# A change to a kernel

A Trainium2 kernel in Tile. Each change is traced through the code before it is run; then its result is given, and at the end why.

## The inputs

From the reference program:

~~~python
D_MODEL = 1024
BATCH = 1
SEQ = 256
DEPTH = 1
GRID_W = 64
CTX_LEN = 256
HEAD_DIM = 64
N_Q_HEADS = 8
N_KV_HEADS = 2
Q_GROUP = N_Q_HEADS // N_KV_HEADS
ATT_Q_W = N_Q_HEADS * HEAD_DIM
ATT_KV_W = N_KV_HEADS * HEAD_DIM
Q_BLOCK = 128
ROPE_THETA = 10000.0
ROPE_AXIS_DIM = HEAD_DIM // 2
HY_W = D_MODEL // 4
HY_ORDER = 2
HY_SHORT = 3
HY_BANDS = 16
HY_EMB = 2 * HY_BANDS + 1
HY_FFN = 64
HY_DECAY_TARGET = 1e-2
HY_DECAY_SHORT_PCT = 0.3
HY_DECAY_LONG_PCT = 1.5
FN_GROUPS = 4
FN_GROUP_W = D_MODEL // 16
FN_W = FN_GROUPS * FN_GROUP_W
MIX_W = ATT_Q_W + HY_W + FN_W
N_BRANCH = 3
OFF_Q = 0
OFF_K = OFF_Q + ATT_Q_W
OFF_V = OFF_K + ATT_KV_W
OFF_HY = OFF_V + ATT_KV_W
OFF_FN = OFF_HY + (HY_ORDER + 1) * HY_W
OFF_GATE = OFF_FN + FN_W
IN_W = OFF_GATE + N_BRANCH * D_MODEL
N_EXPERTS = 16
EXPERT_FF = 2 * D_MODEL
CAPACITY_FACTOR = 2
EPS = 1e-6
DEPTH_2 = 2
RWKV_WIDTH = D_MODEL // 4
RWKV_HEADS = RWKV_WIDTH // HEAD_DIM
RWKV_DECAY_LORA = 64
RWKV_ICLR_LORA = 64
MLA_V = 64
def setup_inputs(seed=0):
    out = dict(first_inputs(seed))
    for name, value in second_inputs(seed + 1).items():
        if name != "x":
            out[name + "_2"] = value
    return out
def setup_inputs(seed=0):
    import zlib
    import numpy as np
    out = dict(_drawn_inputs(seed))
    spreads = {}
    factors = {'ctx': 3.986,
     'norm1_g': 5.975,
     'norm2_g': 6.934,
     'q_gain': 8.0,
     'k_gain': 8.0,
     'hy_short_b': 7.852,
     'hy_f_b1': 6.227,
     'hy_f_b2': 5.088,
     'hy_f_freq': 8.0,
     'rwkv_w_up_2': 8.0,
     'rwkv_a_up_2': 3.103,
     'rwkv_k_k_2': 5.522,
     'rwkv_k_a_2': 5.595,
     'rwkv_ln_g_2': 8.0,
     'rwkv_ln_b_2': 8.0,
     'mla_q_norm_g_2': 8.0,
     'mla_kv_norm_g_2': 8.0,
     'ret_gn_g_2': 7.663}
    for name, (base, spread) in spreads.items():
        noise = np.random.default_rng([zlib.crc32(name.encode()), seed]).standard_normal(out[name].shape)
        drawn = base * np.exp(spread * noise) if base else spread * noise
        out[name] = jnp.asarray(drawn.astype(out[name].dtype))
    for name, factor in factors.items():
        out[name] = (out[name] * factor).astype(out[name].dtype)
    return out
~~~

## The kernel

This version passes the check below. Parts that the changes do not touch are left out, as marked.

~~~python
import math
from contextlib import ExitStack
import numpy as np
import concourse.bass as bass
import concourse.tile as tile
from concourse import mybir
from concourse._compat import with_exitstack
F32 = mybir.dt.float32
F32R = mybir.dt.float32r
I32 = mybir.dt.int32
AF = mybir.ActivationFunctionType
OP = mybir.AluOpType
AX = mybir.AxisListType
PSUM = bass.MemoryType.PSUM
# ... lines 15 to 47 left out
    same = i[:, None] // 16 == i[None, :] // 16
# ... lines 49 to 93 left out
    row = np.repeat(np.arange(4, dtype=f4), 64)
# ... lines 95 to 125 left out
        return self.pool.tile(shape, dt, tag=self.tag, name=name, bufs=self.bufs)
def _setup(ctx, tc, I):
    K = Ctx()
    nc = tc.nc
    K.tc, K.nc, K.I = tc, nc, I
    K.const = ctx.enter_context(tc.tile_pool(name="const", bufs=1))
    K.wp = ctx.enter_context(tc.tile_pool(name="w", bufs=3))
    K.keep = ctx.enter_context(tc.tile_pool(name="keep", bufs=1))
    K.cols = ctx.enter_context(tc.tile_pool(name="cols", bufs=1))
    K.ps = ctx.enter_context(tc.tile_pool(name="ps", bufs=1, space=PSUM))
    K.flip = 0
    cg = K.const.tile([128, _CG.shape[1]], F32, name="cg")
    nc.sync.dma_start(out=cg, in_=I["cg"])
    K.cg = cg
    K.cz = None
# ... lines 141 to 144 left out
    K.G = G
    K.ident = G("ident")
    K.eps = lambda i: cg[:, _OFFG["eps"][0] + i:_OFFG["eps"][0] + i + 1]
    def psum(shape, name="ps"):
        return K.ps.tile(shape, F32, tag="ps", name=name, bufs=2)
    K.psum = psum
    def psuma(shape, name="pa"):
        return K.ps.tile(shape, F32, tag="pa", name=name, bufs=2)
    K.psuma = psuma
    K.dense = 0
    def psumd(shape, name="pd", own=None):
        if own is None:
            own, K.dense = K.dense % 4 == 3, K.dense + 1
        return K.ps.tile(shape, F32, tag="pr" if own else "pd", name=name, bufs=1 if own else 3)
    K.psumd = psumd
    K.psumc = lambda shape, name="pc": psumd(shape, name, False)
    K.psumr = lambda shape, name="pr": psumd(shape, name, True)
    def mm(out, lhsT, rhs, start=True, stop=True, **kw):
        nc.tensor.matmul(out=out, lhsT=lhsT, rhs=rhs, start=start, stop=stop, **kw)
    K.mm = mm
# ... lines 165 to 168 left out
    K.mm3 = mm3
    def tr(out, in_, k=128):
        nc.tensor.transpose(out=out, in_=in_, identity=K.ident[0:k, 0:k])
    K.tr = tr
    K.rings = [(K.wp, 3)]
    K.turn = 0
# ... lines 175 to 184 left out
    K.wload = wload
# ... lines 186 to 191 left out
    K.split_w = split_w
# ... lines 193 to 195 left out
    K.split_to = split_to
    return K
def _ring(K, es, name, n):
    K.rings.append((es.enter_context(K.tc.tile_pool(name=name, bufs=n)), n))
    K.turn = 0
    es.callback(K.rings.pop)
def _sin(K, pool, out, ang, shape, cosine=False):
# ... lines 203 to 214 left out
def _gemv(K, pool, w, bcol, cs, who, out, plus=None, psum=None):
    nc = K.nc
    psum = psum or K.psum
    ps = psum([128, 512], "gemv")
# ... lines 219 to 239 left out
    K.nc.gpsimd.dma_start(out=t, in_=c.rearrange("(u n) -> u n", u=1).to_broadcast([128, 1024]))
    K.nc.scalar.activation(out=t, in_=t, func=AF.Silu)
    return t
def _gemv_by_vector(K, w, bcol, row, out, plus=False):
# ... lines 244 to 256 left out
    def __init__(self, K, tmp, x, zero=None, scale=None, psum=None):
        self.K, self.tmp, self.x, self.zero, self.scale, self.n = K, tmp, x, zero, scale, 0
        self.ps = (psum or K.psum)([128, 64], "stat")
    def add(self, kk):
        K = self.K
        q = self.tmp.tile([128, 256], F32, name="sqx")
        K.nc.scalar.activation(out=q, in_=self.x[:, kk, :], func=AF.Square, bias=0.0 if self.zero is None else self.zero,
                               scale=1.0 if self.scale is None else self.scale[:, kk:kk + 1])
# ... lines 265 to 269 left out
        K = self.K
        r = pool.tile([128, 64], F32, tag="rstd", name="rstd", bufs=1)
        K.nc.scalar.activation(out=r, in_=self.ps, func=AF.Sqrt, bias=K.eps(0))
        K.nc.vector.reciprocal(out=r, in_=r)
        return _spread(K, r)
    def by_token(self, pool):
        K = self.K
        m = pool.tile([128, 64], F32, name="mean")
        K.nc.scalar.activation(out=m, in_=self.ps, func=AF.Copy)
        ps = K.psum([128, 2], "means")
# ... lines 280 to 282 left out
        K.nc.scalar.activation(out=r, in_=ps, func=AF.Sqrt, bias=K.eps(0))
        K.nc.vector.reciprocal(out=r, in_=r)
        return r
def _spread(K, r):
    ps = K.psum([128, 256], "rstds")
    for g in range(4):
        K.mm(ps[:, 64 * g:64 * g + 64], K.G("s16")[:, 2 * g:2 * g + 1].to_broadcast([128, 128]), r, skip_group_check=True)
    return ps
def _stat(K, pool, x, tmp=None):
# ... lines 292 to 297 left out
    K.nc.scalar.activation(out=z, in_=after, func=AF.Sqrt, scale=0.0)
    return z
def _modulated(K, pool, x, r, sc, sh, hi, lo, ks):
    nc = K.nc
    for kk in ks:
        t = pool.tile([128, 256], F32, tag="mod", name="mod", bufs=4)
        nc.vector.scalar_tensor_tensor(out=t, in0=x[:, kk, :], scalar=sc[:, kk:kk + 1], in1=r, op0=OP.mult, op1=OP.mult)
        nc.scalar.activation(out=hi[:, kk, :], in_=t, func=AF.Identity, bias=sh[:, kk:kk + 1])
        nc.vector.scalar_tensor_tensor(out=lo[:, kk, :], in0=t, scalar=sh[:, kk:kk + 1], in1=hi[:, kk, :].bitcast(F32), op0=OP.add, op1=OP.subtract)
def _dense(K, w, order, hi, lo, each, cut=1024):
    po = [K.psumd([128, 2, 256], "do") for _ in range(4)]
# ... lines 309 to 323 left out
def _add_gated(K, x, g, stat=None):
# ... lines 325 to 332 left out
    if K.dbg and name in K.dbg:
        K.nc.sync.dma_start(out=K.dbg[name], in_=ap)
# ... lines 335 to 342 left out
        ps = K.psum([128, 2, 256], "bc")
# ... lines 344 to 350 left out
def _phase_a(K, x, cs2, md, colv, wr, es_b):
    nc, tc, I = K.nc, K.tc, K.I
    with ExitStack() as es8:
        K.sp = es8.enter_context(tc.tile_pool(name="split", bufs=3, side="right"))
        p8 = es8.enter_context(tc.tile_pool(name="p8", bufs=1, side="right"))
        b8 = lambda name, dt=F32, shape=(128, 8, 256): p8.tile(list(shape), dt, tag="b8", name=name, bufs=8)
        o_hi, o_lo = _mixer_parts(K, x, cs2, colv, md, wr, p8, b8)
        _ring(K, es_b, "w2", 10)
        return _project(K, x, o_hi, o_lo, md, wr, b8("sqr"))
def _mixer_parts(K, x, cs2, colv, md, wr, p8, b8):
    nc, tc, I, G = K.nc, K.tc, K.I, K.G
    with ExitStack() as es:
        pl = es.enter_context(tc.tile_pool(name="pl", bufs=1))
        _ring(K, es, "w1", 1)
        es_a = es.enter_context(ExitStack())
        pa = es_a.enter_context(tc.tile_pool(name="pa", bufs=1))
        b2 = lambda name, shape=(128, 2, 256): pa.tile(list(shape), F32, tag="b2", name=name, bufs=4)
        b4 = lambda name, shape: pl.tile(list(shape), F32, tag="b4", name=name, bufs=1)
        p4 = lambda name, shape: pl.tile(list(shape), F32, tag="p4", name=name, bufs=3)
# ... lines 370 to 385 left out
        xt = b8("xt", shape=(128, 2, 1024))
# ... lines 387 to 389 left out
        cx = b8("cx", shape=(128, 2, 1024))
# ... lines 391 to 414 left out
        nc.gpsimd.dma_start(out=hb, in_=I["hy_bias"][0].rearrange("(u o) c -> u (o c)", u=1).to_broadcast([128, 512]))
        gains = pa.tile([128, 2, 64], F32, name="gains")
        nc.gpsimd.dma_start(out=gains[:, 0, :], in_=I["q_gain"].to_broadcast([128, 64]))
        nc.gpsimd.dma_start(out=gains[:, 1, :], in_=I["k_gain"].to_broadcast([128, 64]))
# ... lines 419 to 421 left out
        rxc = p4("rxc", (128, 2, 256))
        rx, rc_ = rxc[:, 0, :], rxc[:, 1, :]
        xc = b8("xc")
        ps = K.psuma([64, 256], "hf1")
# ... lines 426 to 431 left out
        ps = K.psuma([64, 256], "hf2")
# ... lines 433 to 442 left out
        hw = b8("hw", shape=(128, 2, 1024))
        win = A("win", 2)
        for t in range(2):
            for d in range(2):
                ps = K.psuma([128, 2, 256], "hf3")
                K.mm(ps.rearrange("p a b -> p (a b)"), h2[:, t * 128:(t + 1) * 128], fw3[:, d * 512:(d + 1) * 512])
                nc.vector.tensor_tensor(out=hw[:, t, d * 512:(d + 1) * 512].rearrange("p (o c) -> p o c", o=2), in0=ps,
                                        in1=win[:, t:t + 1, :].to_broadcast([128, 2, 256]), op=OP.mult)
        nc.vector.memset(hw[0:1, 0, 512:1024], 0.0)
        ab = b8("ab", shape=(128, 2, 1024))
        nc.scalar.activation(out=ab, in_=hw, func=AF.Abs)
        _gemv(K, t2, wm[:, 0:1024], cv[:, 32:40], cs, 2, shc, psum=K.psumd)
        ps = K.psuma([128, 128], "hsum")
# ... lines 456 to 461 left out
        ps = K.psuma([128, 512], "hinv")
        for g in range(4):
            K.mm(ps[:, g * 128:(g + 1) * 128], G("s16")[:, 2 * g:2 * g + 1].to_broadcast([128, 128]), rq, skip_group_check=True)
        rn = b2("rn", (128, 512))
        nc.scalar.activation(out=rn, in_=ps, func=AF.Copy)
        pq = b8("pqf", shape=(128, 2, 2, 512))
# ... lines 468 to 474 left out
        for f in range(2):
            ps = K.psuma([128, 512], "S1p")
# ... lines 477 to 480 left out
            ps = K.psuma([128, 512], "S2p")
# ... lines 482 to 485 left out
        ps = K.psuma([128, 512], "S3p")
# ... lines 487 to 492 left out
        hh = b8("hh", F32R)
        hl = b8("hl", F32R)
        ch = b8("ch", F32R)
        cl = b8("cl", F32R)
        pq_ = [K.psumd([128, 512], "pq") for _ in range(2)]
        pkv = [K.psumd([128, 2, 256], "pkv") for _ in range(2)]
        for i in range(4):
# ... lines 500 to 502 left out
            for a in range(2):
                kk = 2 * i + a
                wh, wl = K.split_w(w[:, a, :], [128, 768])
                for t in range(2):
                    tk = slice(t * 128, (t + 1) * 128)
# ... lines 508 to 510 left out
                    l = (ch[:, kk, tk], cl[:, kk, tk])
                    K.mm3(pkv[t][:, 1, :], l, (wh[:, 512:768], wl[:, 512:768]), start=False, stop=(kk == 7), skip_group_check=True)
        nc.sync.dma_start(out=ca[:, na:], in_=I["ca"][:, na:])
        qk = b8("qk", shape=(128, 2, 12, 64))
        va = pl.tile([128, 4, 128], F32, name="va")
        for t in range(2):
            nc.scalar.activation(out=qk[:, t, 0:8, :].rearrange("p a b -> p (a b)"), in_=pq_[t], func=AF.Copy)
            nc.scalar.activation(out=qk[:, t, 8:10, :].rearrange("p a b -> p (a b)"), in_=pkv[t][:, 0, 0:128], func=AF.Copy)
            nc.scalar.activation(out=va[:, t, :], in_=pkv[t][:, 0, 128:256], func=AF.Copy)
            nc.scalar.activation(out=qk[:, t, 10:12, :].rearrange("p a b -> p (a b)"), in_=pkv[t][:, 1, 0:128], func=AF.Copy)
            nc.vector.tensor_copy(out=va[:, 2 + t, :], in_=pkv[t][:, 1, 128:256])
# ... lines 522 to 534 stand in the diff
                    pe = pl.tile([128, 512], F32, tag="pe", name="pe", bufs=2)
                    nc.scalar.activation(out=pe, in_=ps, func=AF.Exp, scale=0.125, bias=mx[:, 0:1], accum_out=mx[:, 1:2])
                    nc.vector.reciprocal(out=mx[:, 1:2], in_=mx[:, 1:2])
                    nc.scalar.activation(out=pe, in_=pe, func=AF.Copy, scale=mx[:, 1:2])
                    pt = K.psuma([128, 4, 128], "pt")
                    for j in range(4):
                        K.tr(pt[:, j, :], pe[:, j * 128:(j + 1) * 128])
                    nc.scalar.activation(out=pT[:, :, t * 128:(t + 1) * 128], in_=pt, func=AF.Copy)
            po = K.psuma([128, 256], "po")
            g = hp // 2
            for j in range(4):
                for i in range(2):
                    K.mm(po[64 * i:64 * i + 64, :], va[:, j, g * 64:(g + 1) * 64], pts[i][:, j, :], start=(j == 0), stop=(j == 3),
                         skip_group_check=True)
            K.split_to(o_hi[:, hp, :], o_lo[:, hp, :], po)
        def vec(i, to, plus=None, psum=None):
            _gemv(K, t2, wm[:, i * 1024:(i + 1) * 1024], cv[:, 32 + 8 * i:40 + 8 * i], cs, 1, md[:, to:to + 1, :], plus, psum)
        sq = b8("sq", shape=(128, 2, 12, 64))
        ss = pa.tile([128, 2, 12], F32, name="ssq")
        nc.scalar.activation(out=sq, in_=qk, func=AF.Square)
        nc.vector.tensor_reduce(out=ss, in_=sq, axis=AX.X, op=OP.add)
        nc.scalar.activation(out=ss, in_=ss, func=AF.Sqrt, scale=1.0 / 64, bias=K.eps(0))
# ... lines 557 to 565 stand in the diff
            nc.vector.tensor_tensor(out=q3, in0=q3, in1=ss[:, t, :].rearrange("p (h u) -> p h u", u=1).to_broadcast([128, 12, 64]), op=OP.mult)
            nc.vector.tensor_tensor(out=q3[:, 0:8, :], in0=q3[:, 0:8, :], in1=gains[:, 0:1, :].to_broadcast([128, 8, 64]), op=OP.mult)
            nc.vector.tensor_tensor(out=q3[:, 8:12, :], in0=q3[:, 8:12, :], in1=gains[:, 1:2, :].to_broadcast([128, 4, 64]), op=OP.mult)
            uv = q3[:, 0:10, :].rearrange("p h (i two) -> p h i two", two=2)
            u0, u1 = uv[:, :, :, 0], uv[:, :, :, 1]
            cb = rc[:, t:t + 1, :].to_broadcast([128, 10, 32])
            sb = rs[:, t:t + 1, :].to_broadcast([128, 10, 32])
            ro = p4("ro", (128, 10, 64))
            rv = ro.rearrange("p h (i two) -> p h i two", two=2)
            tm = pa.tile([128, 10, 32], F32, tag="rt", name="rt", bufs=1)
            nc.vector.tensor_tensor(out=rv[:, :, :, 0], in0=u0, in1=cb, op=OP.mult)
# ... lines 577 to 580 left out
            nc.vector.tensor_tensor(out=tm, in0=u1, in1=cb, op=OP.mult)
            nc.vector.tensor_tensor(out=rv[:, :, :, 1], in0=rv[:, :, :, 1], in1=tm, op=OP.add)
            for d in range(2):
                nc.vector.tensor_copy(out=kd[:, t, :, d, :], in_=ro[:, 8:10, :])
                nc.vector.tensor_copy(out=kd[:, 2 + t, :, d, :], in_=q3[:, 10:12, :])
            ps = K.psuma([128, 4, 128], "qTp")
            for j in range(4):
                K.tr(ps[:, j, :], ro[:, 2 * j:2 * j + 2, :].rearrange("p a b -> p (a b)"))
            nc.scalar.activation(out=qT[:, :, t * 128:(t + 1) * 128], in_=ps, func=AF.Copy)
        for g in range(2):
# ... lines 591 to 599 stand in the diff
            w = K.wload([128, 2, 768], win_[i * 256:(i + 1) * 256, 768:1536].rearrange("(a p) n -> p a n", p=128))
            for a in range(2):
                kk = 2 * i + a
                wh, wl = K.split_w(w[:, a, :], [128, 768])
                for n in range(6):
                    s = slice(n * 128, (n + 1) * 128)
                    K.mm3(phy[n // 2][:, n % 2, :], (wh[:, s], wl[:, s]), (hh[:, kk, :], hl[:, kk, :]),
                          start=(kk == 0 and n % 2 == 0), stop=(kk == 7), skip_group_check=True)
        pfn = K.psumd([128, 2, 256], "pfn")
        w = K.wload([128, 8, 256], win_[:, 1536:1792].rearrange("(a p) n -> p a n", p=128))
        for i in range(2):
            wh, wl = K.split_w(w[:, 4 * i:4 * i + 4, :], [128, 4, 256])
            for a in range(4):
                kk = 4 * i + a
                for t in range(2):
                    tk = slice(t * 128, (t + 1) * 128)
                    K.mm3(pfn[:, t, :], (hh[:, kk, tk], hl[:, kk, tk]), (wh[:, a, :], wl[:, a, :]),
                          start=(kk == 0 and t == 0), stop=(kk == 7), skip_group_check=True)
        hyT = b8("hyT", shape=(128, 6, 256))
# ... lines 619 to 633 left out
        vec(2, 3, None, K.psuma); nc.vector.tensor_scalar(out=md[:, 3, :], in0=md[:, 3, :], scalar1=0.5, scalar2=None, op0=OP.mult)
# ... lines 635 to 644 left out
        ps = K.psum([128, 2, 256], "fm2")
# ... lines 646 to 653 left out
        def conv_spec(src, o):
            pA = K.psum([128, 2, 256], "cA")
            pB = K.psum([128, 2, 256], "cB")
            for f in range(2):
                for t in range(2):
                    K.mm(pA[:, f, :], fwd[:, t, f * 128:(f + 1) * 128], src[:, t, :], start=(t == 0), stop=(t == 1), skip_group_check=True)
# ... lines 660 to 663 left out
            oc = slice(o * 256, (o + 1) * 256)
# ... lines 665 to 667 left out
            nc.vector.tensor_tensor(out=xa, in0=pA, in1=S1[:, :, oc], op=OP.mult)
            nc.vector.tensor_tensor(out=xb, in0=pA, in1=S2[:, :, oc], op=OP.mult)
# ... lines 670 to 677 left out
        ps = K.psum([128, 2, 256], "y1")
# ... lines 679 to 686 left out
        ps = K.psum([128, 2, 256], "y2")
# ... lines 688 to 697 left out
        def vec_steps(i, to, row):
            yield from _gemv_by_vector(K, I["w_mod_t"][i - 4], cv[:, 32 + 8 * i:40 + 8 * i], row, md[:, to:to + 1, :], i == 4)
            if i == 2:
                nc.vector.tensor_scalar(out=md[:, to, :], in0=md[:, to, :], scalar1=0.5, scalar2=None, op0=OP.mult)
            if i == 4:
                nc.vector.tensor_tensor(out=md[:, to, :], in0=md[:, to, :], in1=cw[:, 32:40], op=OP.mult)
        def asides():
            row = _silu_row(K, b4("crow", (128, 1024)), I["c"][0])
            for i, to in ((4, 1), (5, 2)):
                yield from vec_steps(i, to, row)
# ... lines 708 to 714 left out
        merged = _merge(K, hh, hl, o_hi, o_lo, b8, {2: lambda: (attend(3), roomier()), 1: lambda: None, 0: lambda: None}, aside)
        for _ in aside:
# ... lines 717 to 719 left out
def _merge(K, hh, hl, o_hi, o_lo, b8, after, aside):
    nc, I = K.nc, K.I
    win_ = I["w_in"][0]
    mT = b8("mT")
    def add(br, sg, j, py):
        js = slice(2 * j, 2 * j + 2)
# ... lines 726 to 732 left out
    for br, chunks in ((2, (6, 7)), (1, (4, 5)), (0, (0, 1, 2, 3))):
        pg = [K.psumd([128, 2, 256], "pg") for _ in range(4)]
        for i in range(4):
            w = K.wload([128, 2, 1024], win_[i * 256:(i + 1) * 256, 1792 + br * 1024:2816 + br * 1024].rearrange("(a p) n -> p a n", p=128))
            for a in range(2):
                kk = 2 * i + a
                wh, wl = K.split_w(w[:, a, :], [128, 1024])
                for _ in range(2):
                    next(aside, None)
                for n in range(8):
                    s = slice(n * 128, (n + 1) * 128)
# ... lines 744 to 746 left out
        sg = b8("sg")
        if br == 0:
            hi, lo = b8("m_hi", F32R), b8("m_lo", F32R)
        for j in range(4):
            nc.scalar.activation(out=sg[:, 2 * j:2 * j + 2, :], in_=pg[j], func=AF.Tanh, scale=0.5)
        py = [K.psumd([128, 2, 256], "py") for _ in range(4)]
        for i in range(len(chunks) // 2):
# ... lines 754 to 756 left out
            for step in ([(0, 1)] if last else [(0,), (1,)]):
                ws = [K.split_w(w[:, a, :], [128, 1024]) for a in step]
                for n in range(8):
                    s = slice(n * 128, (n + 1) * 128)
# ... lines 761 to 771 left out
class Router:
    def __init__(self, K, squares, x, wr, md, zero):
        nc = K.nc
        self.K, self.squares, self.x, self.wr, self.zero, self.n = K, squares, x, wr, zero, 0
        ps = K.psum([128, 16], "lgc")
        for kk in range(8):
            K.mm(ps, md[:, 0, kk:kk + 1].to_broadcast([128, 128]), wr[:, kk, :], start=(kk == 0), stop=(kk == 7))
        self.const = K.cols.tile([128, 16], F32, name="lgc")
        nc.vector.tensor_copy(out=self.const, in_=ps)
        nc.vector.tensor_tensor(out=wr, in0=wr, in1=md[:, 1, :].rearrange("p (k u) -> p k u", u=1).to_broadcast([128, 8, 16]), op=OP.mult)
        self.ps = K.psum([48, 256], "lg")
    def add(self, kk):
        K = self.K
        q = self.squares[:, kk, :]
        K.nc.scalar.activation(out=q, in_=self.x[:, kk, :], func=AF.Square, bias=self.zero)
# ... lines 787 to 790 left out
def _routing(K, pa, x, router, md, xg, half, ow):
    nc = K.nc
    both = pa.tile([48, 256], F32, name="lgs")
    nc.vector.tensor_copy(out=both, in_=router.ps)
    pts = {}
    for t in range(2):
        for j in range(2):
            pt = pts[t, j] = K.psumd([128, 4, 128], "xt")
# ... lines 799 to 821 left out
    ps = K.psum([16, 256], "affT")
# ... lines 823 to 826 left out
    for (t, j), pt in pts.items():
        js = slice(j * 512, (j + 1) * 512)
# ... lines 829 to 839 left out
    mk = wk
    nc.vector.tensor_scalar(out=mk, in0=wk, scalar1=0.0, scalar2=None, op0=OP.is_lt)
    po = pa.tile([16, 256], F32, name="pos")
    nc.vector.tensor_tensor_scan(out=po, data0=mk, data1=mk, initial=0.0, op0=OP.add, op1=OP.max)
    nc.vector.tensor_tensor(out=po, in0=po, in1=mk, op=OP.mult)
    ps = K.psum([128, 2, 16], "posT")
# ... lines 846 to 850 left out
    def gather(g, psum):
        es = slice(8 * g, 8 * g + 8)
        io = K.G("iota").rearrange("p (u s) -> p u s", u=1).to_broadcast([128, 8, 32])
        for t in range(2):
            nc.vector.tensor_tensor(out=oh[:, t, es], in0=io, op=OP.is_equal,
                                    in1=pt[:, t, es].rearrange("p (e u) -> p e u", u=1).to_broadcast([128, 8, 32]))
        for j in range(2):
            ps = [psum([128, 2, 256], "xg") for _ in range(2)]
# ... lines 859 to 878 left out
def _phase_b(K, x, md, fg, router, es_b):
    nc, tc, I = K.nc, K.tc, K.I
    with ExitStack() as es:
# ... lines 882 to 897 left out
        with tc.tile_pool(name="pr", bufs=1, side="right") as pr:
# ... lines 899 to 956 left out
        both = pool.tile([128, 64], F32, tag="rstd", name="both", bufs=1)
# ... lines 958 to 961 left out
        both = _spread(K, both)
# ... lines 963 to 980 left out
def _second_setup(K, pa, ss, cs2, invf):
    nc, I, pc = K.nc, K.I, K.cols
    S = Ctx()
    S.col, S.mod = [], []
    for l in range(2):
# ... lines 986 to 995 left out
        ps = K.psum([128, 128], "rows2T")
# ... lines 997 to 1006 left out
        S.mod.append(pc.tile([128, 9, 8], F32, name=f"mod{l}"))
# ... lines 1008 to 1022 left out
    _sin(K, ss, S.cos, ang, [128, 2, 48], cosine=True)
# ... lines 1024 to 1029 left out
    ps = K.psum([128, 2, 128], "rtabT")
# ... lines 1031 to 1049 left out
    def __init__(self, K, pc, x, r, scale, shift, rest=lambda: None):
        self.a = (K, Shared(pc, "t2", NC2), x, r, scale, shift)
        self.rest = rest
        self.hi = pc.tile([128, 8, 256], F32R, tag="b8", name="hh", bufs=2)
        self.lo = pc.tile([128, 8, 256], F32R, tag="b8", name="hl", bufs=2)
# ... lines 1055 to 1062 left out
        K.sp = es.enter_context(tc.tile_pool(name="split2", bufs=3))
# ... lines 1064 to 1066 left out
        row = _silu_row(K, pf.tile([128, 1024], F32, name="crow"), K.I["c_2"][0]) if vs else None
# ... lines 1068 to 1107 left out
        for _ in aside:
# ... lines 1109 to 1111 left out
        rings, K.rings = K.rings, K.rings[1:]
        h = after(st)
        K.rings = rings
# ... lines 1115 to 1132 left out
def _mix(K, pc, x, l, S, h, after):
    nc, tc, I = K.nc, K.tc, K.I
    w_in = I["w_in_2"][l]
    with ExitStack() as es:
        K.sp = es.enter_context(tc.tile_pool(name="split3", bufs=2))
        pm = es.enter_context(tc.tile_pool(name="pm0", bufs=1))
        P = Ctx()
        P.pool = pm
        tag = lambda pool, t, n: lambda name, shape=(128, 2, 256), dt=F32: pool.tile(list(shape), dt, tag=t, name=name, bufs=n)
        P.c2, P.c4, P.c8 = tag(pc, "t2", NC2), tag(pm, "c4", NC4), tag(pm, "c8", 3)
# ... lines 1143 to 1169 left out
        def shift(n0, nf, pz, zp):
            to = lambda n: zs[:, n, :] if n < 7 else zwa[:, n - 7, :]
# ... lines 1172 to 1244 left out
            R.oh = pc.tile([128, 8, 256], F32R, tag="b8", name="oh", bufs=2)
            R.ol = pc.tile([128, 8, 256], F32R, tag="b8", name="ol", bufs=2)
# ... lines 1247 to 1253 left out
def _retention(K, P, l, S, R):
# ... lines 1255 to 1265 left out
    qT = P.m2("rqT")
    kz = P.m4("rkz", (128, 2, 2, 256))
# ... lines 1268 to 1270 left out
        ps = K.psumr([128, 2, 256], "rT")
# ... lines 1272 to 1285 left out
    for hp in range(2):
        es_ = []
        for i in range(2):
            h = 2 * hp + i
# ... lines 1290 to 1295 left out
            for st in range(2):
                K.mm(ps[:, st, :], kz[:, hp, i, st * 128:(st + 1) * 128], qT[:, hp, :], skip_group_check=True)
            nc.vector.scalar_tensor_tensor(out=e, in0=ps, scalar=0.125, in1=e, op0=OP.mult, op1=OP.mult)
            es_.append(e)
            yield
        ps = K.psumr([128, 256], "rpy")
        for st in range(2):
            for i in range(2):
                h = 2 * hp + i
                K.mm(ps[64 * i:64 * i + 64, :], zv[:, st, h * 64:(h + 1) * 64], es_[i][:, st, :], start=(st == 0), stop=(st == 1), skip_group_check=True)
        nc.scalar.activation(out=y[:, hp, :], in_=ps, func=AF.Copy)
# ... lines 1307 to 1316 left out
    ps = psum([128, 512], "mean")
# ... lines 1318 to 1321 left out
    ps = _inverse_norm(K, alloc, K.G("bdm"), sq, psum, K.eps(eps_i))
    nc.vector.tensor_tensor(out=yf, in0=yf, in1=ps, op=OP.mult)
def _inverse_norm(K, alloc, sums, sq, psum, eps=None):
    nc = K.nc
    ps = psum([128, 128], "var")
# ... lines 1327 to 1335 left out
    ps = psum([128, 512], "ivb")
    for g in range(4):
        for h in range(2):
            K.mm(ps[64 * h:64 * h + 64, g * 128:(g + 1) * 128], K.G("s16")[:, 2 * g + h:2 * g + h + 1].to_broadcast([128, 64]), r, skip_group_check=True)
    return ps
def _latent(K, P, l, S, R):
    nc, I = K.nc, K.I
# ... lines 1343 to 1367 left out
    for ks in ((3, 4), (0, 1), (2,)):
        yield
        ps = K.psuma([128, 2, 256], "cT")
# ... lines 1371 to 1380 left out
    ps = K.psuma([128, 2, 128], "kpT")
# ... lines 1382 to 1387 left out
    sc = float(np.float32(96.0 ** -0.5))
    for g in range(2):
        kT = P.m4("kT", (128, 4, 256))
        nc.gpsimd.tensor_copy(out=kT[64:128], in_=kr[64:128].to_broadcast([64, 4, 256]))
        wt = K.wload([128, 2, 512], I["mla_w_ukv_2"][l][:, g * 512:(g + 1) * 512].rearrange("(a p) n -> p a n", p=128))
        ws = [K.split_w(wt[:, a, :], [128, 512]) for a in range(2)]
        pk = [K.psumc([128, 2, 256], "pk") for _ in range(2)]
        for a in range(2):
            for h in range(4):
                hs = slice(h * 128, h * 128 + 64)
# ... lines 1398 to 1403 left out
        for t in range(2):
            tk = slice(t * 128, (t + 1) * 128)
# ... lines 1406 to 1410 left out
        qT = P.m4("qT", (128, 4, 256))
        wt = K.wload([128, 3, 384], I["mla_w_uq_2"][l][:, g * 384:(g + 1) * 384].rearrange("(a p) n -> p a n", p=128))
        pq = [K.psumc([128, 2, 256], "pq") for _ in range(2)]
# ... lines 1414 to 1423 left out
        for j in range(2):
            js = slice(2 * j, 2 * j + 2)
            nc.scalar.activation(out=qT[0:64, js, :], in_=pq[j][0:64], func=AF.Copy)
            nc.vector.tensor_tensor(out=qT[64:128, js, :], in0=pq[j][64:128],
                                    in1=S.tab[64:128].rearrange("p (u t) -> p u t", u=1).to_broadcast([64, 2, 256]), op=OP.mult)
        for hp in range(2):
            yield
            pT = [P.m2(f"mpT{i}", (128, 2, 256)) for i in range(2)]
            for t in range(2):
                yield
                psc = K.psuma([128, 2, 256], "msc")
                for i in range(2):
                    K.mm(psc[:, i, :], qT[:, 2 * hp + i, t * 128:(t + 1) * 128], kT[:, 2 * hp + i, :], skip_group_check=True)
                mx = P.pool.tile([128, 4], F32, tag="mmx", name="mmx", bufs=3)
                nc.vector.tensor_reduce(out=mx[:, 0:2], in_=psc, axis=AX.X, op=OP.max)
                nc.vector.tensor_scalar(out=mx[:, 0:2], in0=mx[:, 0:2], scalar1=-sc, scalar2=None, op0=OP.mult)
                pe = P.m2("mpe")
                for i in range(2):
                    nc.scalar.activation(out=pe[:, i, :], in_=psc[:, i, :], func=AF.Exp, scale=sc, bias=mx[:, i:i + 1], accum_out=mx[:, 2 + i:3 + i])
# ... lines 1443 to 1445 left out
                pt = K.psuma([128, 4, 128], "mpt")
# ... lines 1447 to 1449 left out
                for i in range(2):
                    nc.scalar.activation(out=pT[i][:, :, t * 128:(t + 1) * 128], in_=pt[:, 2 * i:2 * i + 2, :], func=AF.Copy)
            yield
            po = K.psuma([128, 256], "mpo")
            for k in range(2):
                for i in range(2):
                    K.mm(po[64 * i:64 * i + 64, :], v[:, k, 4 * g + 2 * hp + i, :], pT[i][:, k, :], start=(k == 0), stop=(k == 1), skip_group_check=True)
            n = 2 + 2 * g + hp
# ... lines 1458 to 1463 left out
def _rwkv(K, P, l, S, zs, zwa, res):
    nc, I, G = K.nc, K.I, K.G
    col = S.col[l]
    V, SC, GP = nc.vector, nc.scalar, nc.gpsimd
    c2, c4, c8 = P.c2, P.c4, P.c8
    r, k, v = zs[:, 0:2, :], zs[:, 2:4, :], zs[:, 4:6, :]
    HF = (slice(0, 64), slice(64, 128))
    psd = (K.psum, K.psum)
    up = c2("up")
    for j, nm in enumerate(("rwkv_w_up_2", "rwkv_a_up_2")):
        GP.dma_start(out=up[:, j, :], in_=I[nm][l].rearrange("d r c -> (d r) c"))
    lz = c4("lz", (128, 2, 2, 256))
    GP.memset(lz, 0.0)
    for d in range(2):
        SC.activation(out=lz[HF[d], 0, d, :], in_=zwa[HF[d], 0, :], func=AF.Tanh)
        SC.activation(out=lz[HF[d], 1, d, :], in_=zwa[HF[d], 1, :], func=AF.Copy)
    gl = zs[:, 6, :]
    SC.activation(out=gl, in_=gl, func=AF.Tanh, scale=0.5)
    V.tensor_scalar(out=gl, in0=gl, scalar1=0.5, scalar2=0.5, op0=OP.mult, op1=OP.add)
    tw = c4("tw", (128, 2, 2, 256))
    ta = c4("ta", (128, 2, 2, 256))
    for j, dst, c0 in ((0, tw, 9), (1, ta, 13)):
        for d in range(2):
            ps = psd[d]([128, 2, 256], "wup")
            for ct in range(2):
                K.mm(ps[:, ct, :], up[:, j, ct * 128:(ct + 1) * 128], lz[:, j, d, :], skip_group_check=True)
            for ct in range(2):
                i = c0 + 2 * d + ct
                SC.activation(out=dst[:, d, ct, :], in_=ps[:, ct, :], func=AF.Tanh, scale=0.5, bias=col[:, i:i + 1])
# ... lines 1493 to 1495 left out
    for d in range(2):
        for sgn in (-1.0, 1.0):
            F = P.pool.tile([128, 8, 65], F32, tag="ff", name="ff", bufs=4)
            GP.memset(F[:, :, 0:1], 0.0)
            SC.activation(out=F[:, :, 1:65], in_=tw[:, d].rearrange("p c (n s) -> p (c n) s", s=64), func=AF.Exp, scale=sgn * 0.5 * EHALF,
                          bias=K.eps(3 if sgn < 0 else 5))
            V.tensor_tensor_scan(out=fl(F), data0=fl(F), data1=G("d1"), initial=0.0, op0=OP.mult, op1=OP.add)
            Fs.append(F)
        yield
    kk = c2("kk")
    for ct in range(2):
        SC.activation(out=kk[:, ct, :], in_=k[:, ct, :], func=AF.Copy, scale=col[:, 17 + ct:18 + ct])
    sq = c2("sq")
    SC.activation(out=sq, in_=kk, func=AF.Square)
    kkf = kk.rearrange("p a b -> p (a b)")
    ps = _inverse_norm(K, c2, G("bd1"), sq.rearrange("p a b -> p (a b)"), K.psum)
    V.tensor_tensor(out=kkf, in0=kkf, in1=ps, op=OP.mult)
    kkh = c2("kkh", (128, 512))
    SC.activation(out=kkh, in_=kkf, func=AF.Copy, scale=-0.5)
# ... lines 1515 to 1517 left out
    vz = c4("vz", (128, 4, 2, 128))
    GP.memset(vz[0:64, :, 0, :], 0.0)
    GP.memset(vz[64:128, :, 1, :], 0.0)
    ps = K.psum([128, 4, 128], "vt")
    for s in range(4):
        for par in range(2):
            K.mm(ps[HF[1 - par], s, :], v[:, s // 2, (2 * (s % 2) + par) * 64:(2 * (s % 2) + par + 1) * 64], K.ident, skip_group_check=True)
    for par in range(2):
        SC.activation(out=vz[HF[1 - par], :, par, :], in_=ps[HF[1 - par]], func=AF.Copy)
    D = [Ctx(), Ctx()]
    def prepare(d):
        o = D[d]
        F, Fi = Fs[2 * d], Fs[2 * d + 1]
        E, Fc, Fv = pr(F[:, :, 0:64]), pr(F[:, :, 1:65]), pr(Fi[:, :, 1:65])
        nka = c2("nka", (128, 512))
        V.scalar_tensor_tensor(out=nka, in0=ta[:, d].rearrange("p a b -> p (a b)"), scalar=1.0, in1=kkh, op0=OP.add, op1=OP.mult)
        km = c2("km")
        for ct in range(2):
            SC.activation(out=km[:, ct, :], in_=ta[:, d, ct, :], func=AF.Identity, scale=col[:, 114 + ct:115 + ct], bias=col[:, 116 + ct:117 + ct])
        V.tensor_tensor(out=km, in0=km, in1=k, op=OP.mult)
        o.KR = c4("KR", (128, 2, 4, 2, 64))
        V.tensor_tensor(out=o.KR[:, 0], in0=ch(kk), in1=(E if d == 0 else Fv), op=OP.mult)
        V.tensor_tensor(out=o.KR[:, 1], in0=ch(r), in1=(Fc if d == 0 else Fv), op=OP.mult)
        o.KB = c4("KB", (128, 4, 2, 2, 64))
        nk4 = nka.rearrange("p (s par t) -> p s par t", par=2, t=64)
        for par in range(2):
# ... lines 1544 to 1564 stand in the diff
        V.tensor_tensor(out=Lm, in0=ps, in1=mk[:, d, 0:1, :].to_broadcast([128, 8, 64]), op=OP.mult)
        o.E = c2("E", (128, 8, 64))
        V.tensor_tensor(out=o.E, in0=ps, in1=mk[:, d, 1:2, :].to_broadcast([128, 8, 64]), op=OP.mult)
        o.Lm = Lm
        o.KA = c8("KA", (128, 2, 4, 2, 128))
# ... lines 1570 to 1589 stand in the diff
                for par in range(2):
                    K.tr(ps[:, s, par, :], o.KB[:, 2 * j + s, par].rearrange("p a t -> p (a t)"))
            for hf in range(2):
                SC.activation(out=o.KA[:, hf, 2 * j:2 * j + 2, :, 64:128], in_=ps[:, :, :, 64 * hf:64 * hf + 64], func=AF.Copy)
        yield
        o.X = c4("X", (128, 2, 4, 128))
        ps = psd[d]([128, 4, 128], "pX")
        for s in range(4):
            K.tr(ps[:, s, :], o.KR[:, 0, s].rearrange("p par t -> p (par t)"))
        for hf in range(2):
            SC.activation(out=o.X[:, hf, :, 64:128], in_=ps[:, :, 64 * hf:64 * hf + 64], func=AF.Copy)
        ps = psd[d]([128, 2, 4, 64], "AV")
        for par in range(2):
            for hf in range(2):
                for s in range(4):
                    K.mm(ps[HF[par], hf, s, :], o.AK[:, hf, s, par, :], vz[:, s, par, 64 * hf:64 * hf + 64], skip_group_check=True)
        SC.activation(out=o.X[:, :, :, 0:64], in_=ps, func=AF.Copy)
    i2 = lambda name, shape, n=1: P.pool.tile(list(shape), F32, tag=name, name=name, bufs=n)
    def invert(d):
        o = D[d]
        C = i2("iC", (128, 16, 8))
        V.tensor_reduce(out=C.rearrange("p c s -> p s c"), in_=o.Lm.rearrange("p s (b c) -> p s c b", b=4), axis=AX.X, op=OP.add)
        Nt = c2("iN", (128, 16, 2, 16))
        V.transpose(out=Nt.rearrange("p c b r -> p (c b r)"), in_=C.rearrange("p c (s u) -> p c s u", u=1).to_broadcast([128, 16, 8, 4]))
# ... lines 1614 to 1616 left out
        V.tensor_scalar(out=Ns, in0=Nt[:, :, 0, :], scalar1=sel[:, 0:1], scalar2=None, op0=OP.mult)
        V.scalar_tensor_tensor(out=Ns, in0=Nt[:, :, 1, :], scalar=sel[:, 1:2], in1=Ns, op0=OP.mult, op1=OP.add)
        o.Ns = Ns
        o.T = P.pool.tile([128, 8, 16], F32, tag="iT", name="iT", bufs=2)
        V.tensor_copy(out=o.T, in_=G("tid").rearrange("p (a b) -> p a b", a=8))
    def eliminate(d, i):
# ... lines 1623 to 1625 left out
        V.tensor_tensor(out=tm[:, :, 0:n], in0=o.Ns[:, lo:lo + n, j:j + 1].rearrange("p c u -> p u c").to_broadcast([128, 8, n]),
                        in1=o.T[:, :, j:j + 1].to_broadcast([128, 8, n]), op=OP.mult)
        V.tensor_tensor(out=o.T[:, :, lo:lo + n], in0=o.T[:, :, lo:lo + n], in1=tm[:, :, 0:n], op=OP.subtract)
    def place(d):
# ... lines 1630 to 1632 left out
        for b in range(2):
            V.tensor_scalar(out=W[:, :, b, :], in0=o.T, scalar1=sel[:, b:b + 1], scalar2=None, op0=OP.mult)
        Wt = i2("iX", (128, 8, 8, 2, 2))
        V.transpose(out=Wt.rearrange("p r s b x -> p (r s b x)"), in_=W.rearrange("p r b c -> p (r b c)"))
        Tc = i2("iY", (128, 8, 2, 8))
        tv = Tc.rearrange("p s x r -> p r s x")
        for x_ in range(2):
            V.tensor_tensor(out=tv[:, :, :, x_], in0=Wt[:, :, :, 0, x_], in1=Wt[:, :, :, 1, x_], op=OP.add)
        o.TT = c4("TT", (128, 8, 2, 64))
        tc_ = Tc.rearrange("p s x r -> p s (x r)").rearrange("p s (u c) -> p s u c", u=1)
        for par in range(2):
            pmv = G("pm").rearrange("p (par b) -> p par b", par=2)[:, par].rearrange("p (u b w) -> p u b w", u=1, w=1)
            V.tensor_tensor(out=o.TT[:, :, par, :].rearrange("p s (b c) -> p s b c", b=4), in0=tc_.to_broadcast([128, 8, 4, 16]),
                            in1=pmv.to_broadcast([128, 8, 4, 16]), op=OP.mult)
    def solve(d):
        o = D[d]
        o.MT = c4("MT", (128, 8, 2, 64))
        ps = psd[d]([128, 8, 64], "pM")
        for par in range(2):
            GP.memset(o.MT[HF[1 - par], :, par, :], 0.0)
            for hs in range(8):
                K.mm(ps[HF[par], hs, :], o.E[:, hs, :], o.TT[:, hs, par, :], skip_group_check=True)
        for par in range(2):
            SC.activation(out=o.MT[HF[par], :, par, :], in_=ps[HF[par]], func=AF.Copy)
        yield
        Xf = o.X.rearrange("p h s c -> p (h s) c")
        def apply(lhs, rhs, hf, name):
            ps = psd[d]([128, 4, 128], name)
            for s in range(4):
                for par in range(2):
                    K.mm(ps[HF[par], s, :], lhs[:, 4 * hf + s, par, :], rhs[:, 4 * hf + s, :], skip_group_check=True)
            return ps
        Y0 = c4("Y0", (128, 8, 128))
        for hf in range(2):
            ps = apply(o.TT, Xf, hf, "pY0")
            SC.activation(out=Y0[:, 4 * hf:4 * hf + 4, :], in_=ps, func=AF.Copy)
        yield
        Z = Y0
        for i in range(2):
            Zn = c4(f"Z{i}", (128, 8, 128))
            for hf in range(2):
                hs = slice(4 * hf, 4 * hf + 4)
                ps = apply(o.MT, Z, hf, "pZ")
                V.tensor_tensor(out=Zn[:, hs, :], in0=ps, in1=Y0[:, hs, :], op=OP.add)
# ... lines 1677 to 1679 left out
        for par in range(2):
            Pk = HF[1 - par]
            GP.memset(o.VX[Pk, :, :, par, 64:128], 0.0)
            for hf in range(2):
                SC.activation(out=o.VX[Pk, hf, :, par, 0:64], in_=vz[Pk, :, par, 64 * hf:64 * hf + 64], func=AF.Copy)
        for hf in range(2):
            ps = apply(o.MT, Z, hf, "pZ")
            for par in range(2):
                V.tensor_tensor(out=o.VX[HF[par], hf, :, par, :], in0=ps[HF[par]], in1=Y0[HF[par], 4 * hf:4 * hf + 4, :], op=OP.add)
    yps = []
    def states(d):
# ... lines 1691 to 1696 left out
        for ct in range(2):
            ps = psd[d]([128, 3, 128], "pG")
            for c in range(3):
                s, par = slot(ct, c0 + c)
                for hf in range(2):
                    K.mm(ps[HF[hf], c, :], o.VX[:, hf, s, par, 64:128], o.KA[:, hf, s, par, :], skip_group_check=True)
            kr = o.KR[:, 1, 2 * ct:2 * ct + 2].rearrange("p s par t -> p (s par) t")
            V.tensor_tensor(out=o.RS[:, ct], in0=ps[:, :, 0:64], in1=kr[:, c0:c0 + 3, :], op=OP.add)
            V.tensor_tensor(out=o.HT[:, ct], in0=ps[:, :, 64:128], in1=ib.to_broadcast([128, 3, 64]), op=OP.add)
        yield
        o.Z = c2("Zs", (128, 2, 3, 64))
        ps = psd[d]([128, 2, 3, 64], "pS")
        for hf in range(2):
            for ct in range(2):
                for c in range(3):
                    s, par = slot(ct, d + c)
                    K.mm(ps[HF[hf], ct, c, :], o.KA[:, hf, s, par, 64:128], o.VX[:, hf, s, par, 0:64], skip_group_check=True)
        V.tensor_tensor(out=o.Z.rearrange("p c n s -> p (c n) s") if False else o.Z, in0=ps,
                        in1=o.FC[:, :, 0:3].rearrange("p c (n u) -> p c n u", u=1).to_broadcast([128, 2, 3, 64]), op=OP.mult)
        yield
        o.ST = c2("ST", (128, 3, 2, 64))
        for st in range(3):
            src = st if d == 0 else 3 - st
            if st == 0:
                V.tensor_copy(out=o.ST[:, 0], in_=o.Z[:, :, src - d, :])
                continue
            ps = psd[d]([128, 2, 64], "pC")
            for ct in range(2):
                for hf in range(2):
                    K.mm(ps[HF[hf], ct, :], o.HT[HF[hf], ct, src - c0, :], o.ST[HF[hf], st - 1, ct, :], skip_group_check=True)
            for ct in range(2):
                V.scalar_tensor_tensor(out=o.ST[:, st, ct, :], in0=ps[:, ct, :], scalar=o.FC[:, ct, src - d:src - d + 1], in1=o.Z[:, ct, src - d, :],
                                       op0=OP.mult, op1=OP.add)
        yield
        ps = psd[d]([128, 8, 64], "pY1")
        for hf in range(2):
            for ct in range(2):
                for c in range(4):
                    s, par = slot(ct, c)
                    K.mm(ps[HF[hf], 4 * ct + c, :], o.VX[:, hf, s, par, 0:64], o.KA[:, hf, s, par, 0:64], skip_group_check=True)
        yps.append(ps)
    def carried(d):
        o = D[d]
        c0 = 1 - d
        ps = psd[d]([128, 2, 3, 64], "pY2")
        for ct in range(2):
            for c in range(3):
                st = c if d == 0 else 2 - c
                for hf in range(2):
                    K.mm(ps[HF[hf], ct, c, :], o.ST[HF[hf], st, ct, :], o.RS[HF[hf], ct, c, :], skip_group_check=True)
        V.tensor_tensor(out=y4[:, :, c0:c0 + 3, :], in0=y4[:, :, c0:c0 + 3, :], in1=ps, op=OP.add)
# ... lines 1748 to 1762 left out
    for d in range(2):
# ... lines 1764 to 1770 left out
        if d == 0:
            SC.activation(out=yf, in_=p2, func=AF.Copy)
        else:
            V.tensor_tensor(out=yf, in0=yf, in1=p2, op=OP.add)
# ... lines 1775 to 1777 left out
    GP.dma_start(out=gup, in_=I["rwkv_g_up_2"][l])
    _head_norm(K, c2, y, 1, K.psum)
    rk = c2("rk")
    for ct in range(2):
        SC.activation(out=y[:, ct, :], in_=y[:, ct, :], func=AF.Identity, scale=col[:, 23 + ct:24 + ct], bias=col[:, 25 + ct:26 + ct])
        V.scalar_tensor_tensor(out=rk[:, ct, :], in0=r[:, ct, :], scalar=col[:, 21 + ct:22 + ct], in1=k[:, ct, :], op0=OP.mult, op1=OP.mult)
    ps = K.psum([128, 2, 256], "bonus")
    K.mm(ps.rearrange("p a b -> p (a b)"), G("bd1"), rk.rearrange("p a b -> p (a b)"))
    V.tensor_tensor(out=rk, in0=ps, in1=v, op=OP.mult)
    V.tensor_tensor(out=y, in0=y, in1=rk, op=OP.add)
    ps = K.psum([128, 2, 256], "pg")
    for ct in range(2):
        K.mm(ps[:, ct, :], gup[:, ct * 128:(ct + 1) * 128], gl, skip_group_check=True)
    V.tensor_tensor(out=y, in0=y, in1=ps, op=OP.mult)
    res.y = y
def _second_block(K, x, out, first):
    nc, tc, I, S = K.nc, K.tc, K.I, K.S
    with ExitStack() as es:
        pc = es.enter_context(tc.tile_pool(name="pc", bufs=1))
        t2 = Shared(pc, "t2", NC2)
        n = _OFFZ["r1"][0]
        K.cz = pc.tile([128, n], F32, name="cz")
        nc.gpsimd.dma_start(out=K.cz, in_=I["cz"][:, 0:n])
        def then(l, i, *vs):
            def f(st):
                _dump(K, f"x{'cab'[i // 3]}{l - (i == 0)}", x)
                h = Normed(K, pc, x, st.done(pc), S.mod[l][:, i + 1, :], S.mod[l][:, i, :])
                for v in vs:
                    S.vec(t2, *v, K.psuma)
# ... lines 1807 to 1823 left out
        pts = [[K.psumd([128, 4, 128], "oT") for _ in range(2)] for _ in range(2)]
        for kk in range(8):
            g = t2.tile([128, 256], F32, name="xg")
            nc.vector.tensor_scalar(out=g, in0=x[:, kk, :], scalar1=S.final_g[:, kk:kk + 1], scalar2=None, op0=OP.mult)
            for t in range(2):
                K.tr(pts[kk // 4][t][:, kk % 4, :], g[:, t * 128:(t + 1) * 128])
        r = st.by_token(po)
        for j in range(2):
            for t in range(2):
                js = slice(j * 512, (j + 1) * 512)
                pf = pts[j][t].rearrange("p a b -> p (a b)")
# ... lines 1835 to 1841 left out
    I = dict(zip(_INS + ["w_mod_t", "w_ada_t", "cg", "ca", "cz"], args[:-1]))
# ... lines 1843 to 1859 left out
def kernel(**inputs):
# ... lines 1861 to 1869 left out
    for name, a in data.items():
        arrays[f"in_{name}_dram"] = a
        args.append(nc.dram_tensor(f"in_{name}_dram", a.shape, mybir.dt.from_np(a.dtype), kind="ExternalInput").ap())
    for i, (shape, dtype) in enumerate(_OUTS):
        dt = mybir.dt.from_np(np.dtype(dtype))
        args.append(nc.dram_tensor(f"out_{i}_dram", shape, dt, kind="ExternalOutput").ap())
# ... lines 1876 to 1879 left out
~~~

## The check

Each version is built for the chip and then run in the instruction-level simulator with its race detector on. The run must end, and the outputs must be finite and agree with the reference within bounds. A version can fail by a data race, a semaphore race, a deadlock, NaN or inf, wrong values, a read of memory that it has not written, or a refusal by the build. The simulator fills memory that was never written with NaN and refuses most reads of bytes that still belong to an earlier tile. Tile gives a tile its slot at its first write; tiles of one tag take their slots in the order in which the code first writes them, while other ready work may be reordered; a deadlock over slots is found when the kernel is built.

## Change 1, to the kernel above

~~~diff
--- before.py
+++ after.py
@@ -522,13 +522,14 @@
         o_hi = b8("o_hi", F32R)
         o_lo = b8("o_lo", F32R)
         def attend(hp):
-            pts = []
-            for i in range(2):
-                pT = p4("pT", (128, 4, 256))
-                pts.append(pT)
-                for t in range(2):
-                    ps = K.psuma([128, 512], "sc")
-                    K.mm(ps, qT[:, hp, t * 128:(t + 1) * 128], kz[:, hp // 2, i, :])
+            pts = [p4("pT", (128, 4, 256)) for _ in range(2)]
+            for t in range(2):
+                scs = [K.psuma([128, 512], "sc") for _ in range(2)]
+                for i in range(2):
+                    hf = slice(64 * i, 64 * i + 64)
+                    K.mm(scs[i], qT[hf, hp, t * 128:(t + 1) * 128], kz[hf, hp // 2, :])
+                for i in range(2):
+                    ps, pT = scs[i], pts[i]
                     mx = pl.tile([128, 2], F32, tag="mx", name="mx", bufs=4)
                     nc.vector.tensor_reduce(out=mx[:, 0:1], in_=ps, axis=AX.X, op=OP.max)
                     nc.vector.tensor_scalar(out=mx[:, 0:1], in0=mx[:, 0:1], scalar1=-0.125, scalar2=None, op0=OP.mult)
@@ -557,9 +558,7 @@
         nc.vector.reciprocal(out=ss, in_=ss)
         qT = pl.tile([128, 4, 256], F32, name="qT")
         kd = p4("kd", (128, 4, 2, 2, 64))
-        kz = b8("kz", shape=(128, 2, 2, 512))
-        nc.gpsimd.memset(kz[64:128, :, 0, :], 0.0)
-        nc.gpsimd.memset(kz[0:64, :, 1, :], 0.0)
+        kz = b8("kz", shape=(128, 2, 512))
         rc, rs = A("rc", 2), A("rs", 2)
         for t in range(2):
             q3 = qk[:, t, :, :]
@@ -591,9 +590,7 @@
             ps = K.psuma([128, 4, 128], "kTp")
             for j in range(4):
                 K.tr(ps[:, j, :], kd[:, j, g, :, :].rearrange("p a b -> p (a b)"))
-            for i in range(2):
-                hf = slice(64 * i, 64 * i + 64)
-                nc.scalar.activation(out=kz[hf, g, i, :], in_=ps[hf].rearrange("p a b -> p (a b)"), func=AF.Copy)
+            nc.scalar.activation(out=kz[:, g, :], in_=ps.rearrange("p a b -> p (a b)"), func=AF.Copy)
         K.S = _second_setup(K, pa, t2, cs2, A("invf"))
         phy = [K.psumd([128, 2, 256], "phy") for _ in range(3)]
         for i in range(4):
@@ -1544,21 +1541,14 @@
             V.tensor_tensor(out=o.KB[:, :, par, 1 - par, :], in0=ch(km)[:, :, par, :], in1=(Fv if d == 0 else E)[:, :, par, :], op=OP.mult)
             V.tensor_tensor(out=o.KB[:, :, par, par, :], in0=nk4[:, :, par, :], in1=(Fv if d == 0 else E)[:, :, par, :], op=OP.mult)
         yield
-        o.KZ = []
-        for hf in range(2):
-            z = c4("KZ", (128, 2, 4, 2, 64))
-            GP.memset(z[HF[1 - hf]], 0.0)
-            SC.activation(out=z[HF[hf]], in_=o.KR[HF[hf]], func=AF.Copy)
-            o.KZ.append(z)
         o.FC = P.pool.tile([128, 2, 4], F32, name=f"FC{d}")
         V.tensor_copy(out=o.FC.rearrange("p c (n u) -> p (c n) u", u=1), in_=F[:, :, 64:65])
     def products(d):
         o = D[d]
         ps = psd[d]([128, 8, 64], "pN")
-        for par in range(2):
-            for hf in range(2):
-                for s in range(4):
-                    K.mm(ps[HF[par], 4 * hf + s, :], o.KZ[hf][:, 0, s, par, :], o.KB[:, s, par, par, :], skip_group_check=True)
+        for s in range(4):
+            for par, hf in ((0, 0), (1, 1), (0, 1), (1, 0)):
+                K.mm(ps[HF[par], 4 * hf + s, :], o.KR[HF[hf], 0, s, par, :], o.KB[HF[hf], s, par, par, :], skip_group_check=True)
         yield
         mk = G("mkn").rearrange("p (d m j) -> p d m j", d=2, m=2)
         Lm = c2("Lm", (128, 8, 64))
@@ -1570,20 +1560,21 @@
         o.AK = c4("AK", (128, 2, 4, 2, 64))
         yield
         m1 = G("mk1").rearrange("p (d a t) -> p d a t", d=2, a=2)
-        for hf in range(2):
-            for j in range(2):
-                ps = psd[d]([128, 2, 2, 2, 64], "pA")
-                for s in range(2):
-                    for par in range(2):
-                        K.mm(ps[:, s, par], o.KB[:, 2 * j + s, par].rearrange("p a t -> p (a t)"), o.KZ[hf][:, :, 2 * j + s, par, :],
+        for j in range(2):
+            pss = [psd[d]([128, 2, 2, 2, 64], "pA") for _ in range(2)]
+            for s in range(2):
+                for par in range(2):
+                    for hf in range(2):
+                        K.mm(pss[hf][:, s, par], o.KB[HF[hf], 2 * j + s, par].rearrange("p a t -> p (a t)"), o.KR[HF[hf], :, 2 * j + s, par, :],
                              start=True, stop=True, skip_group_check=True)
-                p4 = ps.rearrange("p s par a t -> p (s par) a t")
+            for hf in range(2):
+                p4 = pss[hf].rearrange("p s par a t -> p (s par) a t")
                 js = slice(4 * j, 4 * j + 4)
                 V.tensor_tensor(out=o.AK[:, hf].rearrange("p s par t -> p (s par) t")[:, js, :], in0=p4[:, :, 0, :],
                                 in1=m1[:, d, 0:1, :].to_broadcast([128, 4, 64]), op=OP.mult)
                 V.tensor_tensor(out=o.KA[:, hf].rearrange("p s par t -> p (s par) t")[:, js, 0:64], in0=p4[:, :, 1, :],
                                 in1=m1[:, d, 1:2, :].to_broadcast([128, 4, 64]), op=OP.mult)
-                yield
+            yield
         for j in range(2):
             ps = psd[d]([128, 2, 2, 128], "pT")
             for s in range(2):
~~~

### Trace

1. The hunks.
- Hunk 1, `attend`: loops become t outer, i inner; two "sc" tiles (tag "pa", bufs=2) are written before either softmax; score matmuls contract over 64 partitions `hf`; both "pT" tiles (tag "p4", bufs=3) are named up front.
- Hunk 2: `kz` (tag "b8") shrinks to (128, 2, 512); two GpSimd memsets go.
- Hunk 3: one ScalarE copy of "kTp" into `kz[:, g, :]` replaces two half copies.
- Hunk 4, `prepare`/`products`: the `o.KZ` tiles (tag "c4") go; the "pN" matmuls (tag "ps", one tile [128, 8, 64]) read `o.KR[HF[hf]]` and `o.KB[HF[hf]]`, in a new order.
- Hunk 5: "pA" becomes two live tiles `pss` (tag "ps", bufs=2), one per hf, with 64-partition operands; one `yield` per j.

2. Hunks 2 and 3, contents of `kz`. `kd[:, t, :, d, :]` holds each key head twice, for d = 0 and 1. The transpose of `kd[:, j, g, :, :]` therefore puts head g on partitions 0-63 and again on 64-127. The new copy moves [128, 512] to [128, 512] for g = 0 and 1, so every byte of `kz` is written. The removed memsets ordered only the zero halves, which are gone.

3. Hunk 1, values and banks. `qT[:, hp, :]` holds head 2hp on partitions 0-63 and head 2hp+1 on 64-127. Before, the zero half of `kz` cancelled the other head; now `qT[hf]` against `kz[hf]` contracts the same 64 terms. Both operands start at 0 or both at 64. The two matmuls are neighbours on TensorE from different row tiles. Do they share a bank? `scs[0]` and `scs[1]` are two live tiles of 512 fp32, a 2 KiB bank each, so they are apart.

4. Hunk 1, "pa" slots A and B, taking both as free at entry.
- t=0: sc0 takes A, sc1 takes B. For i=0, "pt" needs a slot. sc0 is released after the `tensor_reduce` and the `Exp`, neither of which needs "pt"; the transposes read `pe` in SBUF. pt0 takes A.
- i=1: sc1 is released after its `Exp`; pt1 takes B, or A once the copy into `pT` is done.
- t=1: the next two "sc" wait on the two copies of pt0 and pt1, which need only slots for `pT`.
- `po` follows the last "pt". No cycle forms among these tiles.
Tag "pe" has 2 slots and "mx" has 4; each `pe` is released by its four transposes.

5. Hunk 1, "p4" slots. The old code also held both `pT` until the `po` matmuls, so the peak stays at 2 of 3. First writes go pts[0], then pts[1]. The second now comes at t=0 instead of after i=0 ends. `rxc`, `kd` and `ro` have their printed readers earlier than `attend`, and none depends on it.

6. Hunk 4, values. `o.KZ[hf]` was `o.KR` with the other half zeroed, so slicing both operands by `HF[hf]` gives the same sum. `o.KR[:, 0]`, `o.KR[:, 1]` and all four (par, a) blocks of `o.KB` are written in `prepare` on 128 partitions. No printed line still names `o.KZ`. `o.KR` already lived until `states`; tag "c4" loses two tiles per direction.

7. Hunk 4, the PSUM tile. `ps = psd[d]([128, 8, 64], "pN")` is 512 fp32 per partition, exactly one bank. The operands' start partition sets the row tile (hf), the output's start partition sets the column tile (par). Trip s=0:
- m1 (0,0): rows 0-63, output partitions 0-63, columns 0-63.
- m2 (1,1): rows 64-127, partitions 64-127, columns 256-319.
- m3 (0,1): rows 64-127, partitions 0-63, columns 256-319.
- m4 (1,0): rows 0-63, partitions 64-127, columns 0-63.
Trip s=1 repeats this at columns 64-127 and 320-383; trip s=3 ends at 192-255 and 448-511. Each of the 16 blocks is written once with `start=True`, which clears bits and not data, so the values survive if the writes are ordered.

8. Are writes from different row tiles into one bank and quadrant ordered? Adjacent pairs first: m1/m2 differ in row tile and in quadrants; m2/m3 share a row tile; m3/m4 differ in both; m4/m5 share rows 0-63. The order keeps direct neighbours apart. Pairs at distance two do not escape: m1 (row tile 0) and m3 (row tile 64) both write quadrants 0-1 of this bank, at disjoint columns. m2 and m4 do the same on quadrants 2-3, and m3 and m5 again on 0-1.

9. What stands between m1 and m3? Only queue order and m2. The Trainium skill, "TensorE: Matmul & The Clock Gate", states that matmuls start and end in program order, and that matmuls on distinct row groups run concurrently, starting a few ns apart. m2 can thus start while m1 streams. m3 occupies rows 64-127 by columns 0-63 of the array, a tile that m1 does not use. Sharing a row group with m2 may hold m3's weight load behind m2, but nothing ties m3's start to the completion of m1's PSUM writes. The Trainium skill, "PSUM — Partial Sum Buffer", states that different row tiles cannot access one bank at the same time, that software must synchronise them, and that two such writes of one tiling mode into one bank and quadrant raise the collision error; a different address within the bank and quadrant does not help. Tile gives two TensorE instructions queue order only, and the loop adds no wait. In the old loop every matmul used all 128 rows, so there was a single row tile. The new loop leaves m1 and m3 unordered in one bank and quadrant.

10. Hunk 5, banks and values. hf is innermost, so neighbours alternate row tiles, but `pss[0]` receives only rows 0-63 and `pss[1]` only rows 64-127. Each is 512 fp32, its own bank. Shapes: lhsT [64, 128], rhs [64, 2, 64], output [128, 2, 64]. All four (s, par) blocks of each tile are written before the VectorE reads.

11. Hunk 5, "ps" slots. Both slots of the tag are now needed together. This direction's "pN" is released by the `Lm` and `o.E` products, printed before the `yield`. For j=0 both tiles are written and fully read before the `yield`; j=1 waits on those four reads. Could the other direction hold a slot across this? Its "pN" does span a `yield`. The driver of the two `products` generators is in lines left out, so this cannot be settled; in lockstep both "pN" tiles would be read two yields before the first "pA". The "pN" readers need slots of `c2` only, whose use is unchanged.

12. Weighing. The attention hunks and hunk 5 keep one bank per row tile and preserve values. The slot question of step 11 is only possible, and rests on unseen lines; a cycle there would stop the build first. The "pN" loop writes one bank and quadrant from two row tiles with no wait, on every schedule, first at m1/m3 of layer 0. The ordering of the pairs lowers the risk only if one intervening matmul counts as order. The forecast is a PSUM bank conflict in `products`, reported as a data race.

Verdict before the run: it fails with a data race (chance of passing: 30 in 100).

### Result

The version failed with a data race.

~~~text
PsumBankConflict: PSUM bank conflict (core 0): PE WRITE(pN_9332) and the earlier PE WRITE(pN_9332) both use PSUM bank 0, partitions 0-31, and nothing orders them: the earlier instruction is PE instruction #5678 and engine PE is only synchronized with PE instructions through #5656. PSUM collision: two Tensor Engine matmuls from different row tiles (stationary operands at SBUF partitions 0 and 64, tiling mode 64x64) write the same PSUM bank quadrant (partitions 0-63 and 0-63) without ordering. The PE array runs different row tiles of one tiling mode concurrently; on trn2 this is NRT error 1004 (PSUM_COLLISION) at 4 or more fp32 columns per matmul and silently wrong sums at 1-2 columns.
Prior Instruction I-9333 :  PE Matmult out=[dt.float32@pN_9332_set:[[512, 64], [1, 64]]] in=[dt.float32@KB_9275_set:[[1024, 64], [1, 64]], dt.float32@KR_9272_set:[[1024, 64], [1, 64]]] start_tensor_calc=True stop_tensor_calc=True tile_size=(64, 64) tile_position=(0, 0) 
Current Instruction I-9335 :  PE Matmult out=[dt.float32@pN_9332_set+256:[[512, 64], [1, 64]]] in=[dt.float32@KB_9275_set+65536:[[1024, 64], [1, 64]], dt.float32@KR_9272_set+65536:[[1024, 64], [1, 64]]] start_tensor_calc=True stop_tensor_calc=True tile_size=(64, 64) tile_position=(64, 0) 
~~~

## Trying a fix

Steps 7 to 9 found this fault. I-9333 is m1, with operands at partition 0; I-9335 is m3, with operands at partition 64 and output at `pN_9332_set+256`. Both write partitions 0-63 of bank 0. Each row tile needs its own "pN" tile, as "pA" already has.

~~~diff
--- before.py
+++ after.py
@@ -1546,14 +1546,16 @@
     def products(d):
         o = D[d]
-        ps = psd[d]([128, 8, 64], "pN")
+        yield
+        pns = [psd[d]([128, 4, 64], "pN") for _ in range(2)]
         for s in range(4):
             for par, hf in ((0, 0), (1, 1), (0, 1), (1, 0)):
-                K.mm(ps[HF[par], 4 * hf + s, :], o.KR[HF[hf], 0, s, par, :], o.KB[HF[hf], s, par, par, :], skip_group_check=True)
-        yield
+                K.mm(pns[hf][HF[par], s, :], o.KR[HF[hf], 0, s, par, :], o.KB[HF[hf], s, par, par, :], skip_group_check=True)
         mk = G("mkn").rearrange("p (d m j) -> p d m j", d=2, m=2)
         Lm = c2("Lm", (128, 8, 64))
-        V.tensor_tensor(out=Lm, in0=ps, in1=mk[:, d, 0:1, :].to_broadcast([128, 8, 64]), op=OP.mult)
+        for hf in range(2):
+            V.tensor_tensor(out=Lm[:, 4 * hf:4 * hf + 4, :], in0=pns[hf], in1=mk[:, d, 0:1, :].to_broadcast([128, 4, 64]), op=OP.mult)
         o.E = c2("E", (128, 8, 64))
-        V.tensor_tensor(out=o.E, in0=ps, in1=mk[:, d, 1:2, :].to_broadcast([128, 8, 64]), op=OP.mult)
+        for hf in range(2):
+            V.tensor_tensor(out=o.E[:, 4 * hf:4 * hf + 4, :], in0=pns[hf], in1=mk[:, d, 1:2, :].to_broadcast([128, 4, 64]), op=OP.mult)
         o.Lm = Lm
         o.KA = c8("KA", (128, 2, 4, 2, 128))
~~~

Each `pns[hf]` takes only row tile hf, and two live tiles never share a bank, so m1 and m3 part. The four products fill all of `Lm` and `o.E`. Both slots of tag "ps" are now needed at once; with the `yield` moved ahead of the matmuls, neither tile is held across one, and the count of yields stays. A hidden fault in the unseen driver or in the "pA" loop remains possible but unlikely. Chance of passing: 88 in 100.

The patched version passed the check.

The run confirms that separate banks for the two row tiles in `pns` end the conflict; the patched version was not run on a chip. The patch cures the fault and puts no wait between the two row tiles' writes; each pass now needs both slots of tag "ps", so its first writes may wait for a slot. It gives up the `yield` between the "pN" matmuls and their products, a point where other work could be issued; no run shows that moving it was needed. It keeps the change's half-partition operands. The printed lines show no other place to mend.

## Why change 1 failed

The rule stands in the message and in the Trainium skill, "PSUM — Partial Sum Buffer", which agree: different row tiles of one tiling mode must not write one bank and quadrant unsynchronised, disjoint columns included. Before the change the zero-padded `o.KZ[hf]` protected this tile, because every "pN" matmul used all 128 rows.

A chip is exposed too: overlapping writes of 64 columns, above the threshold of 4, give error 1004 (not run on a chip).

The trace in hindsight. Steps 8 and 9 decided it, with the columns and row tiles of step 7.

Step 11 is false in "read two yields before the first "pA"": one `yield` lies between the `Lm` and `o.E` products and the "pA" loop.

Step 5 rested on left-out lines for the readers of `rxc`, step 11 on the left-out driver. Step 12's "layer 0" is likely; the message names no layer.

The slot doubt of step 11 is settled: the failing version built and ran, and the patched version keeps the paired "pA" tiles. The hedge about one intervening matmul is settled for the checker: it does not count as order.

To carry over. When zero-padded 128-row matmul operands are replaced by partition slices, list each matmul's row tile, tiling mode, bank and quadrant, and compare all unsynchronised pairs, not only neighbours. Where different row tiles of one tiling mode write the same bank and quadrant, give each its own PSUM tile or order the writes.
